# A change to a kernel

A Trainium2 kernel in raw Bass. Each change is traced through the code before it is run; then its result is given, and at the end why.

## The inputs

From the reference program:

~~~python
D_MODEL = 1024
BATCH = 1
SEQ = 256
DEPTH = 2
N_HEADS = 8
HEAD_DIM = 64
ATTN_WIDTH = N_HEADS * HEAD_DIM
ROT_DIM = HEAD_DIM // 4
ROPE_THETA = 500000.0
MOBA_BLOCK = 256
MOBA_TOPK = 3
Q_CHUNK = 32
CONV_WIDTH = D_MODEL // 2
CONV_KERNEL = 31
D_FF = 4 * D_MODEL
IN_COLS = 3 * ATTN_WIDTH + 2 * CONV_WIDTH + 2 * D_MODEL
DN_ALPHA = (2 * DEPTH) ** 0.25
DN_BETA = (8 * DEPTH) ** -0.25
ADA_SCALE = 0.1
LN_EPS = 1e-5
NEG_INF = -1e30
BLOCK = 128
A_HEADS = 8
A_PATTERNS = ((128, 1), (512, 4), (2048, 16))
A_WIDTH = A_HEADS * HEAD_DIM
B_HEADS = 4
B_QK_DIM = HEAD_DIM
B_V_DIM = 2 * HEAD_DIM
B_WIDTH = B_HEADS * B_V_DIM
C_HEADS = 8
C_Q_RANK = 768
C_KV_RANK = 256
C_NOPE = 64
C_ROPE = 32
C_V = 64
C_WIDTH = C_HEADS * C_V
ROPE_THETA_2 = 10000.0
REL_BUCKETS = 32
REL_MAX_DIST = 2048
IN_SIZES = (A_WIDTH, A_WIDTH, A_WIDTH,
            2 * B_HEADS * B_QK_DIM, 2 * B_HEADS * B_QK_DIM, B_WIDTH,
            C_Q_RANK, C_KV_RANK, C_ROPE)
N_BRANCH = 3
EPS = 1e-6
def setup_inputs(seed=0):
    out = dict(first_inputs(seed))
    for name, value in second_inputs(seed + 1).items():
        if name != "x":
            out[name + "_2"] = value
    return out
def setup_inputs(seed=0):
    import zlib
    import numpy as np
    out = dict(_drawn_inputs(seed))
    spreads = {}
    factors = {'conv_dw_b': 3.523,
     'conv_ln_g': 8.0,
     'conv_ln_b': 8.0,
     'lambda_q2_2': 3.32,
     'mla_q_norm_g_2': 8.0,
     'mla_kv_norm_g_2': 3.379}
    for name, (base, spread) in spreads.items():
        noise = np.random.default_rng([zlib.crc32(name.encode()), seed]).standard_normal(out[name].shape)
        drawn = base * np.exp(spread * noise) if base else spread * noise
        out[name] = __import__('jax').numpy.asarray(drawn.astype(out[name].dtype))
    for name, factor in factors.items():
        out[name] = (out[name] * factor).astype(out[name].dtype)
    return out
~~~

## The kernel

This version passes the check below. Parts that the changes do not touch are left out, as marked.

~~~python
from contextlib import ExitStack
import concourse.bass as bass
import numpy as np
from concourse import mybir
F32 = mybir.dt.float32
F32R = mybir.dt.float32r
I32 = mybir.dt.int32
ALU = mybir.AluOpType
ACT = mybir.ActivationFunctionType
AX = mybir.AxisListType.X
P = 128
SEQ = 256
TOKS = SEQ // P
D = 1024
DC = D // P
LAYERS = 2
NT = 512
KG = 2
RING = 4
HEADS, HD = 8, 64
AW = HEADS * HD
CONV_K = 31
CW = D // 2
# ... lines 24 to 31 left out
TRI = 3 * P
# ... lines 33 to 41 left out
class Pos:
    def __init__(self, k, *regs):
        self.k, self.regs = k, regs
    def __add__(self, j):
        return Pos(self.k + j, *self.regs)
    def over(self, n):
        assert all(step % n == 0 for _, step in self.regs)
        return Pos(self.k // n, *((r, step // n) for r, step in self.regs))
    def slot(self, n):
        assert all(step % n == 0 for _, step in self.regs)
        return self.k % n
    def count(self, extra=0, times=1):
        value = (self.k + extra) * times
        for r, step in self.regs:
            value = r * (step * times) + value
        return value
def twice(n, h=0):
    return Pos(2 * n.k + h, *((r, 2 * s) for r, s in n.regs))
def settle(eng, sem):
    eng.wait_ge(sem, 1)
class Weights:
    def __init__(self, nc, ctx, tag, dmas):
        sb = lambda n, dt: ctx.enter_context(nc.sbuf_tensor(f"{n}_{tag}", [P, RING, KG * NT], dt))
        sem = lambda n: ctx.enter_context(nc.semaphore(f"{n}_{tag}"))
        self.raw, self.hi, self.lo = sb("w_raw", F32), sb("w_hi", F32R), sb("w_lo", F32R)
        self.raw_in = [sem(f"w_raw_in{s}") for s in range(RING)]
        self.hi_done, self.lo_done, self.used = sem("w_hi_done"), sem("w_lo_done"), sem("w_used")
# ... lines 69 to 74 left out
        for place, src in parts:
            sp.dma_start(place(self.raw[:, s, :]), src).then_inc(self.raw_in[s], 16)
    def split_hi(self, act, pos, cols=KG * NT):
        s = pos.slot(RING)
        act.wait_ge(self.raw_in[s], pos.over(RING).count(1, 16 * self.dmas))
        act.wait_ge(self.used, pos.count(1))
        act.copy(self.hi[:, s, 0:cols], self.raw[:, s, 0:cols]).then_inc(self.hi_done, 1)
    def split_lo(self, dve, pos, cols=KG * NT):
        s = pos.slot(RING)
        dve.wait_ge(self.hi_done, pos.count(1))
        dve.tensor_tensor(self.lo[:, s, 0:cols], self.raw[:, s, 0:cols], self.hi[:, s, 0:cols].bitcast(F32),
                          ALU.subtract).then_inc(self.lo_done, 1)
    def multiply(self, pe, pos, lhs, k0, width, chunks, outs, first, last, tile_end=True,
                 vacant=None):
        s = pos.slot(RING)
        lhs_hi, lhs_lo = lhs
        pe.wait_ge(self.lo_done, pos.count(RING + 1))
        for tok, out in enumerate(outs):
            if vacant:
                vacant(tok)
            for c in range(chunks):
                a_hi = lhs_hi[:, k0 + c, tok * P:(tok + 1) * P]
                a_lo = lhs_lo[:, k0 + c, tok * P:(tok + 1) * P]
                w_hi = self.hi[:, s, c * width:(c + 1) * width]
                w_lo = self.lo[:, s, c * width:(c + 1) * width]
                pe.matmul(out, a_hi, w_hi, start=first and c == 0, stop=False)
                pe.matmul(out, a_hi, w_lo, start=False, stop=False)
                mm = pe.matmul(out, a_lo, w_hi, start=False, stop=last and c == chunks - 1)
            if last and tile_end and tok == 0:
                mm.then_inc(self.tile0_done, 1)
        mm.then_inc(self.used, 1)
# ... lines 106 to 112 left out
        self.bank = [ctx.enter_context(nc.psum_tensor(f"turn{b}_{tag}", [P, NT], F32)) for b in range(2)]
        sem = lambda n: ctx.enter_context(nc.semaphore(f"{n}_{tag}"))
# ... lines 115 to 118 left out
    def turn(self, pe, pos, parts):
        b = pos.slot(2)
        pe.wait_ge(self.free[b], pos.over(2).count(1))
        for rows, cols, src in parts:
            k = src.shape[0]
            if k == P:
                t = pe.transpose(self.bank[b][0:rows, cols], src, self.ident)
            else:
                t = pe.matmul(self.bank[b][0:rows, cols], src, self.ident[0:k, 0:k], start=True, stop=True)
        t.then_inc(self.full, 1)
    def taken(self, eng, pos):
        eng.wait_ge(self.free[pos.slot(2)], pos.over(2).count(2))
    def take(self, act, pos, out, rows=P, cols=NT, scale=1.0, view=None):
        b = pos.slot(2)
        act.wait_ge(self.full, pos.count(1))
        src = self.bank[b][0:rows, 0:cols]
        return act.activation(out, view(src) if view else src, ACT.Copy, scale=scale).then_inc(self.free[b], 1)
    def take_hi(self, act, pos, out, cols=NT, scale=1.0, view=None):
# ... lines 137 to 139 left out
        act.activation(out, view(src) if view else src, ACT.Copy, scale=scale).then_inc(self.hi, 1)
    def take_lo(self, dve, pos, split, out, hi, cols=NT, scale=1.0, view=None):
# ... lines 142 to 146 left out
class Heads:
    def __init__(self, nc, ctx, tag, score_banks, turn_banks):
        sb = lambda n, s: ctx.enter_context(nc.sbuf_tensor(f"{n}_{tag}", s, F32))
        sem = lambda n: ctx.enter_context(nc.semaphore(f"{n}_{tag}"))
# ... lines 151 to 159 left out
        self.S, self.T = score_banks, turn_banks
# ... lines 161 to 164 left out
    def scores(self, pe, n, turns, turn, packed):
        turns.taken(pe, turn)
        turns.taken(pe, turn + 1)
        pe.wait_ge(self.out_done, n.count(1))
        for h in range(2):
            if packed:
                q, k = (self.qkT[h * HD:(h + 1) * HD, x, 0:SEQ] for x in range(2))
            else:
                q, k = (self.qkT[0:QH, h, x * SEQ:(x + 1) * SEQ] for x in range(2))
            pe.matmul(self.S[h][:, 0:P], q[:, 0:P], k[:, 0:P], start=True, stop=True)
            mm = pe.matmul(self.S[h][:, P:TRI], q[:, P:SEQ], k[:, 0:SEQ], start=True, stop=True)
        mm.then_inc(self.scored, 1)
# ... lines 177 to 197 left out
    def turn(self, pe, n, h, ident):
        pe.wait_ge(self.p_ready, twice(n, h).count(1))
        for b in range(3):
            t = pe.transpose(self.T[h][:, b * P:(b + 1) * P], self.p[h][:, b * P:(b + 1) * P], ident)
        t.then_inc(self.pT_full, 1)
    def take(self, act, n, h):
        act.wait_ge(self.pT_full, twice(n, h).count(1))
        act.copy(self.pT[h][:, :], self.T[h][:, 0:TRI]).then_inc(self.pT_ready, 1)
# ... lines 206 to 213 left out
    def out_hi_part(self, act, n, out):
        act.wait_ge(self.out_full, n.count(1))
        act.copy(out, self.S[0][:, 0:SEQ]).then_inc(self.out_hi, 1)
    def out_lo_part(self, dve, n, out, hi):
        dve.wait_ge(self.out_hi, n.count(1))
        dve.tensor_tensor(out, self.S[0][:, 0:SEQ], hi.bitcast(F32), ALU.subtract).then_inc(self.out_done, 1)
# ... lines 220 to 230 left out
T_IN, T_FF = IN1 // NT, FF1 // NT
Q0, K0, V0, A0, G0 = (n * AW for n in range(5))
GA0 = 5 * AW
GC0 = GA0 + D
PAIRS = HEADS // 2
G_IN, G_SQ, G_HALF = T_IN * 4, 8, 4
G1 = G_IN + 2 * G_HALF + G_SQ + T_FF * 8
N_TILES = T_IN + 2 + 2 + 2 + T_FF
F_W, F_U, F_PAIR = 0, 2, 6
# ... lines 240 to 242 left out
F_H = F_U2 + 4
F_ALL = F_H + 2 * T_FF
# ... lines 245 to 250 left out
def first_block(nc, dr, x_res, ident, hide, ones, small):
    ctx = ExitStack()
    with ctx:
        sb = lambda n, s, dt=F32: ctx.enter_context(nc.sbuf_tensor(n, s, dt))
        sem = lambda n: ctx.enter_context(nc.semaphore(n))
        bank = lambda n: ctx.enter_context(nc.psum_tensor(n, [P, NT], F32))
        W = Weights(nc, ctx, "a", 1)
        prod = [bank(f"prod{t}_a") for t in range(TOKS)]
        acc = [bank(f"acc{n}_a") for n in range(4)]
        T = Turns(nc, ctx, "a", ident)
        H = Heads(nc, ctx, "a", acc[0:2], acc[2:4])
        uT = (sb("uT_hi", [P, DC, SEQ], F32R), sb("uT_lo", [P, DC, SEQ], F32R))
        aT = (sb("aT_hi", [P, 4, SEQ], F32R), sb("aT_lo", [P, 4, SEQ], F32R))
        cT = tuple(part[:, 0:4, :] for part in uT)
        proj = sb("proj", [P, TOKS, IN1])
        u_rows, y_rows = proj[:, :, 0:D], proj[:, :, 0:D]
        u2_rows, tmp_rows = proj[:, :, D:2 * D], proj[:, :, 2 * D:2 * D + NT]
# ... lines 268 to 285 stand in the diff
        ang, turns_k = sb("ang", [P, 2, TOKS, RH]), sb("turns_k", [P, 2, TOKS, RH])
        trig = sb("trig", [P, 2, TOKS, RH])
        rope_tmp = [sb(f"rope_tmp{n}", [P, TOKS, HEADS, RH]) for n in range(4)]
        stats, mv = sb("stats", [P, TOKS, 2, 6]), sb("mv", [P, TOKS, 2])
# ... lines 290 to 297 stand in the diff
        prod_free = [sem(f"prod_free{t}_a") for t in range(TOKS)]
        proj_in, glu_sig = sem("proj_in"), sem("glu_sig")
        conv_done, conv_mv, conv_rstd = sem("conv_done"), sem("conv_mv"), sem("conv_rstd")
# ... lines 301 to 319 stand in the diff
                                 .rearrange("a (c p) n -> p (a c) n", p=P)))
            sp.dma_start(c_col[:, :], dr["c"].rearrange("a (k p) -> p (a k)", p=P),
                         allow_slow_non_contiguous=True).then_inc(first_in, 16)
            sp.dma_start(pos_i[:, :], dr["positions"].rearrange("a (t p) -> p (a t)", p=P),
# ... lines 324 to 354 stand in the diff
                                else slice(f * NT, (f + 1) * NT))
                def down(f, pos):
# ... lines 357 to 366 left out
        def _(pool):
            def norm_rstd(n, ready, done, tok):
                pool.wait_ge(ready, n)
                pool.tensor_tensor(var_eps[:, tok:tok + 1], mv[:, tok, 1:2], eps, ALU.add)
                pool.drain()
                pool.tensor_tensor(rstd[:, tok:tok + 1], var_eps[:, tok:tok + 1], half_neg, ALU.pow).then_inc(done, 1)
            with pool.Fori(0, LAYERS) as l:
                settle(pool, x_ready)
                pool.wait_ge(x_ready, layer(l, 0, TOKS).count(1))
                ls = bass.ds(l, 1)
                pool.dma_start(conv_rows[0:CONV_K, :], dr["conv_dw_w"][ls].rearrange("a k c -> (a k) c")).then_inc(vec_in, 16)
# ... lines 378 to 387 stand in the diff
                        pool.wait_ge(u2_ready, layer(l, TOKS - 1, TOKS).count(1))
                        for n, name in enumerate(("ln_ffn_g", "ln_ffn_b")):
                            pool.dma_start(ln_vec[:, n, :], dr[name][ls, :].to_broadcast([P, D])).then_inc(vec_in, 16)
# ... lines 391 to 393 left out
        def _(act):
            def split(pos, n=4):
                for g in range(n):
                    W.split_hi(act, pos + g)
            def take_tile(tile, last_group, outs, func=ACT.Copy, scale=1.0, done=None):
# ... lines 399 to 416 stand in the diff
                    T.take(act, layer(l, F_W + n, F_ALL), conv_wT[:, 2 * n:2 * n + 2, :], cols=2 * (CONV_K + 1),
                           view=lambda s: s.rearrange("p (c k) -> p c k", c=2))
                for n in range(4):
                    T.take_hi(act, layer(l, F_U + n, F_ALL),
                              uT[0][:, 4 * (n % 2):4 * (n % 2) + 4, n // 2 * P:(n // 2 + 1) * P],
                              view=lambda s: s.rearrange("p (c t) -> p c t", c=4))
                with act.Fori(0, 4) as t:
                    split(Pos(4, (l, G1), (t, 4)), 3)
# ... lines 425 to 457 stand in the diff
                    act.activation(conv_sig[:, tok, :], conv_tok[:, tok, :], ACT.Tanh, scale=0.5).then_inc(conv_tanh, 1)
                for n in range(2):
                    T.take_hi(act, layer(l, F_CONV + n, F_ALL), cT[0][:, :, n * P:(n + 1) * P], scale=0.5,
                              view=lambda s: s.rearrange("p (c t) -> p c t", c=4))
                split(layer(l, G_IN + 2 * G_HALF, G1))
                for n in range(4):
                    T.take_hi(act, layer(l, F_M + n, F_ALL),
                              uT[0][:, 4 * (n // 2):4 * (n // 2) + 4, n % 2 * P:(n % 2 + 1) * P], scale=0.5,
                              view=lambda s: s.rearrange("p (c t) -> p c t", c=4))
# ... lines 467 to 469 left out
                for n in range(4):
                    T.take_hi(act, layer(l, F_U2 + n, F_ALL),
                              uT[0][:, 4 * (n % 2):4 * (n % 2) + 4, n // 2 * P:(n // 2 + 1) * P],
                              view=lambda s: s.rearrange("p (c t) -> p c t", c=4))
                at += 4
                def hidden(tile, last_group, fill):
# ... lines 476 to 478 left out
                    for tok in range(TOKS):
                        T.take_hi(act, fill + tok, aT[0][:, :, tok * P:(tok + 1) * P],
                                  view=lambda s: s.rearrange("p (c t) -> p c t", c=4))
                split(layer(l, at + 4, G1))
                hidden(layer(l, N_TILES - T_FF, N_TILES), layer(l, at + 3, G1), layer(l, F_H, F_ALL))
                with act.Fori(1, T_FF) as f:
                    split(Pos(at, (l, G1), (f, 8)))
                    split(Pos(at + 4, (l, G1), (f, 8)))
                    hidden(Pos(N_TILES - T_FF, (l, N_TILES), (f, 1)), Pos(at - 1, (l, G1), (f, 8)),
                           Pos(F_H, (l, F_ALL), (f, 2)))
        @block.vector
        def _(dve):
# ... lines 491 to 507 stand in the diff
                dve.scalar_tensor_tensor(out, scale, 1.0, x, ALU.add, ALU.mult)
                dve.drain()
                return dve.tensor_tensor(out, out, shift, ALU.add)
# ... lines 511 to 516 left out
            def normed(rows, tok, ready, n, g, b):
                dve.wait_ge(ready, n)
                dve.tensor_scalar(rows, rows, mv[:, tok, 0:1], rstd[:, tok:tok + 1], ALU.subtract, ALU.mult)
                dve.drain()
# ... lines 521 to 527 stand in the diff
            dve.wait_ge(c_tanh, 1)
# ... lines 529 to 534 stand in the diff
            for f in range(2):
                for tok in range(TOKS):
                    dve.tensor_scalar(ang[:, f, tok, :], freq[:, :], pos_f[:, tok:tok + 1], None, ALU.mult)
# ... lines 538 to 545 left out
            for part in TWO_PI_PARTS:
                dve.drain()
                dve.scalar_tensor_tensor(flat(ang), flat(turns_k), -part, flat(ang), ALU.mult, ALU.add)
            dve.drain()
            dve.tensor_scalar(ang[:, 0], ang[:, 0], 0.5 * np.pi, None, ALU.add)
# ... lines 551 to 562 stand in the diff
                split(layer(l, 0, G1))
                for n in range(4):
                    place = lambda p: p[:, 4 * (n % 2):4 * (n % 2) + 4, n // 2 * P:(n // 2 + 1) * P]
# ... lines 566 to 575 stand in the diff
                    dve.wait_ge(prod_free[tok], layer(l, 4, N_TILES).count(2))
                cos, sin = (trig[:, f].unsqueeze(2).to_broadcast([P, TOKS, HEADS, RH]) for f in range(2))
# ... lines 578 to 580 left out
                with dve.Fori(0, PAIRS) as t:
                    n = Pos(0, (l, PAIRS), (t, 1))
                    fill = Pos(F_PAIR, (l, F_ALL), (t, 4))
                    nxt = Pos(24, (l, G1), (t, 4))
# ... lines 585 to 590 left out
                    T.taken(dve, layer(l, F_W, F_ALL))
                    T.taken(dve, layer(l, F_W + 1, F_ALL))
                    dve.tensor_copy(conv_w[:, :], conv_wT[:, bass.ds(t, 1), :].rearrange("p a k -> p (a k)"))
# ... lines 594 to 604 stand in the diff
                                      conv_w[:, CONV_K:CONV_K + 1], ALU.mult, ALU.add)
                    dve.tensor_scalar(conv_acc[1][:, :], hpad[:, 1:1 + SEQ], conv_w[:, 1:2], None, ALU.mult)
# ... lines 607 to 611 left out
                    dve.drain()
                    dve.tensor_tensor(conv_acc[0][:, :], conv_acc[0][:, :], conv_acc[1][:, :], ALU.add)\
# ... lines 614 to 620 stand in the diff
                for tok in range(TOKS):
                    normed(conv_tok[:, tok, :], tok, conv_rstd, layer(l, tok, TOKS).count(1),
                           cln_vec[:, 0, :], cln_vec[:, 1, :]).then_inc(conv_y, 1)
                at = G_IN
                for j in range(2):
                    W.split_lo(dve, layer(l, at + 4 + 2 * j, G1))
                    W.split_lo(dve, layer(l, at + 5 + 2 * j, G1))
                    for tok in range(TOKS):
                        W.wait_tile(dve, tok, layer(l, T_IN + j, N_TILES), layer(l, at + 2 * j + 1, G1))
                        dve.scalar_tensor_tensor(y_rows[:, tok, j * NT:(j + 1) * NT],
                                                 proj[:, tok, GA0 + j * NT:GA0 + (j + 1) * NT], 1.0, prod[tok][:, :],
                                                 ALU.add, ALU.mult).then_inc(prod_free[tok], 1)
                for tok in range(TOKS):
                    dve.wait_ge(conv_tanh, layer(l, tok, TOKS).count(1))
                    dve.scalar_tensor_tensor(conv_tok[:, tok, :], conv_sig[:, tok, :], 1.0, conv_tok[:, tok, :],
                                             ALU.add, ALU.mult).then_inc(conv_ready, 1)
                for n in range(2):
                    place = lambda p: p[:, :, n * P:(n + 1) * P]
# ... lines 639 to 641 left out
                for j in range(2):
                    W.split_lo(dve, layer(l, at + 4 + 2 * j, G1))
                    W.split_lo(dve, layer(l, at + 5 + 2 * j, G1))
                    for tok in range(TOKS):
                        W.wait_tile(dve, tok, layer(l, T_IN + 2 + j, N_TILES), layer(l, at + 2 * j + 1, G1))
                        dve.scalar_tensor_tensor(tmp_rows[:, tok, :], proj[:, tok, GC0 + j * NT:GC0 + (j + 1) * NT],
                                                 1.0, prod[tok][:, :], ALU.add, ALU.mult).then_inc(prod_free[tok], 1)
                    dve.drain()
                    for tok in range(TOKS):
                        y = y_rows[:, tok, j * NT:(j + 1) * NT]
                        dve.tensor_tensor(y, y, tmp_rows[:, tok, :], ALU.add).then_inc(merged, 1)
                    dve.drain()
                for n in range(4):
                    place = lambda p: p[:, 4 * (n // 2):4 * (n // 2) + 4, n % 2 * P:(n % 2 + 1) * P]
# ... lines 656 to 662 left out
                def add_residual(j):
                    cols = slice(j * NT, (j + 1) * NT)
                    dve.drain()
                    for tok in range(TOKS):
# ... lines 667 to 673 stand in the diff
                        W.wait_tile(dve, tok, layer(l, T_IN + 4 + j, N_TILES), layer(l, at + 4 * j + 3, G1))
                        residual(j, tok, prod[tok][:, :], 0).then_inc(prod_free[tok], 1)
# ... lines 676 to 681 stand in the diff
                    modulate(u2_rows[:, tok, :], x_res[:, tok, :], ada_rest[:, 2, :], ada_rest[:, 1, :])\
                        .then_inc(u2_ready, 1)
                for n in range(4):
                    place = lambda p: p[:, 4 * (n % 2):4 * (n % 2) + 4, n // 2 * P:(n // 2 + 1) * P]
                    T.take_lo(dve, layer(l, F_U2 + n, F_ALL), layer(l, S_U2 + n, S_ALL), place(uT[1]), place(uT[0]),
                              view=lambda s: s.rearrange("p (c t) -> p c t", c=4))
                at += G_SQ
                def hidden(tile, fill, split_n):
# ... lines 690 to 693 left out
                    for tok in range(TOKS):
                        place = lambda p: p[:, :, tok * P:(tok + 1) * P]
                        T.take_lo(dve, fill + tok, split_n + tok, place(aT[1]), place(aT[0]),
                                  view=lambda s: s.rearrange("p (c t) -> p c t", c=4))
# ... lines 698 to 704 left out
                for j in range(2):
                    dve.wait_ge(W.used, layer(l, G1 - 3 + 2 * j, G1).count(RING + 1))
# ... lines 707 to 711 left out
                dve.wait_ge(vec_in, layer(l, 8, 8).count(0, 16))
                for tok in range(TOKS):
                    normed(x_res[:, tok, :], tok, ln_rstd, layer(l, TOKS + tok, 2 * TOKS).count(1),
                           ln_vec[:, 0, :], ln_vec[:, 1, :]).then_inc(x_ready, 1)
        @block.tensor
        def _(pe):
            def vacated(tile_n):
                return lambda tok: pe.wait_ge(prod_free[tok], tile_n.count(1))
            def tile(pos, tile_n, lhs, k0, groups, outs):
# ... lines 721 to 745 stand in the diff
                             conv_rows[:, (2 * n + c) * P:(2 * n + c + 1) * P]) for c in range(2)])
                for n in range(4):
                    pe.wait_ge(u_ready, layer(l, n // 2, TOKS).count(1))
                    rows_turn(layer(l, F_U + n, F_ALL), u_rows[:, n // 2, :], 4 * (n % 2))
                with pe.Fori(0, 4) as t:
# ... lines 751 to 779 stand in the diff
                    tile(layer(l, at + 2 * j, G1), layer(l, T_IN + j, N_TILES), aT, 0, 2, outs)
# ... lines 781 to 802 left out
                def hidden_turn(f, per):
                    for tok in range(TOKS):
                        pe.wait_ge(h_ready, Pos(tok, (l, TOKS * T_FF), *per(TOKS)).count(f * TOKS + 1))
# ... lines 806 to 864 left out
def second_block(nc, dr, scratch, x_res, ident, hide, ones, small):
    ctx = ExitStack()
    with ctx:
        sb = lambda n, s, dt=F32: ctx.enter_context(nc.sbuf_tensor(n, s, dt))
        sem = lambda n: ctx.enter_context(nc.semaphore(n))
        bank = lambda n: ctx.enter_context(nc.psum_tensor(n, [P, NT], F32))
        W = Weights(nc, ctx, "b", 2)
        prod = [bank(f"prod{t}_b") for t in range(TOKS)]
        acc = [bank(f"acc{n}_b") for n in range(4)]
        T = Turns(nc, ctx, "b", ident)
        H = Heads(nc, ctx, "b", acc[0:2], acc[2:4])
        uT = (sb("hT_hi", [P, DC, SEQ], F32R), sb("hT_lo", [P, DC, SEQ], F32R))
        aT = (sb("yaT_hi", [P, 4, SEQ], F32R), sb("yaT_lo", [P, 4, SEQ], F32R))
        bT = (sb("ybT_hi", [P, 4, SEQ], F32R), sb("ybT_lo", [P, 4, SEQ], F32R))
        cT = tuple(part[:, 0:4, :] for part in uT)
        proj = sb("proj_b", [P, TOKS, IN2])
# ... lines 881 to 907 left out
        mix_in, vec_in = sem("mix_g_in"), sem("vec_in_b")
# ... lines 909 to 918 left out
        def layer(r, const, per):
            return Pos(const, (r, per))
        def pair(l, n, *regs):
            return Pos(n, (l, PER), *regs)
# ... lines 923 to 940 left out
                def in_tile(t, pos):
                    for g in range(4):
                        rows(pos + g, ws["w_in"], g * KG * P, bass.ds(t * IN2_W, IN2_W), IN2_W)
# ... lines 944 to 1023 left out
            def split(pos, n, cols=KG * NT):
                for g in range(n):
                    W.split_hi(act, pos + g, cols)
            def take_tile(tile, last_group, outs, cols):
                for tok, out in enumerate(outs):
                    W.wait_tile(act, tok, tile, last_group)
                    act.copy(out, prod[tok][:, 0:cols]).then_inc(prod_free[tok], 1)
# ... lines 1031 to 1162 left out
            def split(pos, n, cols=KG * NT):
                for g in range(n):
                    W.split_lo(dve, pos + g, cols)
# ... lines 1166 to 1367 left out
            def vacated(tile_n):
                return lambda tok: pe.wait_ge(prod_free[tok], tile_n.count(1))
# ... lines 1370 to 1502 left out
def program(nc, dr, out, scratch, blocks=(1, 2)):
    with ExitStack() as ctx:
        sb = lambda n, s, dt=F32: ctx.enter_context(nc.sbuf_tensor(n, s, dt))
        x_res = sb("x_res", [P, TOKS, D])
        ident, hide = sb("ident", [P, P]), sb("hide", [P, TRI])
        ones, small = sb("ones", [P, P]), sb("small", [P, 3, 4])
# ... lines 1509 to 1534 left out
    pos = np.arange(SEQ)
# ... lines 1536 to 1565 left out
    arrays, dr = {}, {}
# ... lines 1567 to 1569 left out
        dr[name] = nc.dram_tensor(f"in_{name}_dram", a.shape, mybir.dt.from_np(a.dtype), kind="ExternalInput").ap()
# ... lines 1571 to 1575 left out
~~~

## The check

Each version is built for the chip and then run in the instruction-level simulator with its race detector on. The run must end, and the outputs must be finite and agree with the reference within bounds. A version can fail by a data race, a semaphore race, a deadlock, NaN or inf, wrong values, a read of memory that it has not written, or a refusal by the build. The simulator fills memory that was never written with NaN and refuses most reads of bytes that still belong to an earlier tile.

## Change 1, to the kernel above

~~~diff
--- before.py
+++ after.py
@@ -268,18 +268,19 @@
         conv_tok, conv_sig = proj[:, :, A0:A0 + CW], proj[:, :, G0:G0 + CW]
         r_rows, h_rows = proj[:, :, 2 * D + NT:3 * D], proj[:, :, 3 * D:3 * D + NT]
         ada_raw = sb("ada_raw", [P, 4, D])
-        ada_acc = sb("ada_acc", [P, D])
-        ada_b = proj[0:1, 1, GC0:GC0 + D]
+        ada_acc = proj[:, 0, 0:D]
+        ada_b = (sb("ada_b", [1, D])[:, :], proj[0:1, 1, 0:D])
         ada_first = sb("ada_first", [P, LAYERS, 2, D])
         ada_rest = sb("ada_rest", [P, 4, D])
         ln_vec = sb("ln_vec", [P, 2, D])
-        cln_vec = sb("cln_vec", [P, 2, CW])
+        cln_vec = ln_vec[:, 0, :].rearrange("p (n c) -> p n c", n=2)
         conv_rows = proj[0:CONV_K + 1, 0, GC0:GC0 + CW]
         conv_wT = sb("conv_wT", [P, 4, CONV_K + 1])
         conv_w = sb("conv_w", [P, CONV_K + 1])
         glu_rows = sb("glu_rows", [P, TOKS, P])
         hpad = sb("hpad", [P, CONV_K - 1 + SEQ])
         conv_acc = [sb(f"conv_acc{n}", [P, SEQ]) for n in range(2)]
+        c_wide = sb("c_wide", [P, DC, P])
         c_col, c_act = sb("c_col", [P, DC]), sb("c_act", [P, DC])
         pos_i, pos_f = sb("pos_i", [P, TOKS], I32), sb("pos_f", [P, TOKS])
         freq = sb("freq", [P, RH])
@@ -290,8 +291,9 @@
         var_eps, rstd = sb("var_eps", [P, TOKS]), sb("rstd", [P, TOKS])
         eps, half_neg = small[:, 0, 0:1], small[:, 2, 0:1]
         ada_in = [sem(f"ada_in{s}") for s in range(4)]
-        ada_used, ada_b_in, ada_acc_done, ada_summed, ada_taken = (
-            sem(n) for n in ("ada_used", "ada_b_in", "ada_acc_done", "ada_summed", "ada_taken"))
+        ada_used = [sem(f"ada_used{s}") for s in range(2)]
+        ada_b_in = [sem(f"ada_b_in{s}") for s in range(2)]
+        ada_acc_done, ada_summed, ada_taken = sem("ada_acc_done"), sem("ada_summed"), sem("ada_taken")
         first_in, freq_in, c_tanh, c_ready = sem("first_in"), sem("freq_in"), sem("c_tanh"), sem("c_ready")
         ang_ready, trig_ready = sem("ang_ready"), sem("trig_ready")
         vec_in, u_ready, u2_ready = sem("vec_in"), sem("u_ready"), sem("u2_ready")
@@ -301,19 +303,18 @@
         conv_y, conv_tanh, conv_ready = sem("conv_y"), sem("conv_tanh"), sem("conv_ready")
         merged, h_ready = sem("merged"), sem("h_ready")
         ln_stats, ln_rstd, x_ready = sem("ln_stats"), sem("ln_rstd"), sem("x_ready")
-        ADA_N = LAYERS * 2 * DC
+        ADA_N = LAYERS * 2
         def layer(r, const, per):
             return Pos(const, (r, per))
         block = ctx.enter_context(nc.Block())
         @block.sync
         def _(sp):
-            def ada_chunk(n, row, v, l):
-                sp.wait_ge(ada_used, n.count(1))
-                sp.dma_start(ada_raw[:, n.slot(4), :], dr["w_ada"][bass.ds(l, 1), row:row + P, bass.ds(v * D, D)]
+            def ada_chunk(n, used_n, row, l, cols):
+                sp.wait_ge(ada_used[n.slot(2)], used_n.count(1))
+                sp.dma_start(ada_raw[:, n.slot(4), :], dr["w_ada"][bass.ds(l, 1), row:row + P, cols]
                              .rearrange("a p n -> (a p) n")).then_inc(ada_in[n.slot(4)], 16)
-            def ada_bias(n, v, l):
-                sp.wait_ge(ada_summed, n.count(1))
-                sp.dma_start(ada_b[:, :], dr["b_ada"][bass.ds(l, 1), bass.ds(v * D, D)]).then_inc(ada_b_in, 16)
+            def ada_bias(place, l, cols):
+                sp.dma_start(ada_b[place], dr["b_ada"][bass.ds(l, 1), cols]).then_inc(ada_b_in[place], 16)
             def weights(pos, src, rows, col):
                 W.load(sp, pos, (lambda place: place.rearrange("p (c n) -> p c n", c=KG),
                                  src[:, rows if not isinstance(rows, int) else slice(rows, rows + KG * P), col]
@@ -324,31 +325,38 @@
                          allow_slow_non_contiguous=True).then_inc(first_in, 16)
             sp.dma_start(freq[:, :], dr["inv_freq"].to_broadcast([P, RH])).then_inc(freq_in, 16)
             with sp.Fori(0, LAYERS) as l:
-                with sp.Fori(0, 2) as v:
-                    n = Pos(0, (l, 2), (v, 1))
-                    ada_bias(n, v, l)
-                    for k in range(DC):
-                        ada_chunk(Pos(k, (l, 2 * DC), (v, DC)), k * P, v, l)
+                for v in range(2):
+                    sp.wait_ge(ada_summed, layer(l, 1 - v, 2).count(1))
+                    ada_bias(v, l, slice(v * D, (v + 1) * D))
+                for k in range(DC):
+                    for v in range(2):
+                        ada_chunk(layer(l, 2 * k + v, 2 * DC), layer(l, k, DC), k * P, l, slice(v * D, (v + 1) * D))
             with sp.Fori(0, LAYERS) as l:
                 ls = bass.ds(l, 1)
                 w_in, w_up, w_down = dr["w_in"][ls], dr["w_up"][ls], dr["w_down"][ls]
-                for g in range(4):
-                    weights(layer(l, g, G1), w_in, g * KG * P, slice(0, NT))
-                with sp.Fori(0, 4) as t:
-                    ada_bias(Pos(LAYERS * 2, (l, 4), (t, 1)), t + 2, l)
+                def in_tile(t, pos):
                     for g in range(4):
-                        weights(Pos(4 + g, (l, G1), (t, 4)), w_in, g * KG * P, bass.ds(t * NT + NT, NT))
-                        for k in (2 * g, 2 * g + 1):
-                            ada_chunk(Pos(ADA_N + k, (l, 4 * DC), (t, DC)), k * P, t + 2, l)
-                with sp.Fori(5, T_IN) as t:
-                    for g in range(4):
-                        weights(Pos(g, (l, G1), (t, 4)), w_in, g * KG * P, bass.ds(t * NT, NT))
+                        weights(pos + g, w_in, g * KG * P, bass.ds(t * NT, NT))
+                def ada_vector(t, n, chunk, used):
+                    sp.wait_ge(ada_summed, n.count(2))
+                    ada_bias(0, l, bass.ds(t * D + 2 * D, D))
+                    for k in range(DC):
+                        ada_chunk(chunk + k, used + k // 2, k * P, l, bass.ds(t * D + 2 * D, D))
+                with sp.Fori(0, T_IN - PAIRS + 1) as t:
+                    in_tile(t, Pos(0, (l, G1), (t, 4)))
+                with sp.Fori(0, PAIRS - 1) as t:
+                    in_tile(t + (T_IN - PAIRS + 1), Pos(4 * (T_IN - PAIRS + 1), (l, G1), (t, 4)))
+                    ada_vector(t, Pos(ADA_N, (l, 4), (t, 1)), Pos(ADA_N * DC, (l, 4 * DC), (t, DC)),
+                               Pos(LAYERS * DC, (l, 2 * DC), (t, DC // 2)))
                 at = G_IN
                 for w, groups in ((dr["w_attn_br"][ls], 2), (dr["w_conv_pw"][ls], 2), (dr["w_out"][ls], 4)):
                     for t in range(2):
                         for g in range(groups):
                             weights(layer(l, at, G1), w, g * KG * P, slice(t * NT, (t + 1) * NT))
                             at += 1
+                    if at == G_IN + G_HALF:
+                        ada_vector(3, layer(l, ADA_N + 3, 4), layer(l, (ADA_N + 3) * DC, 4 * DC),
+                                   layer(l, LAYERS * DC + 3 * DC // 2, 2 * DC))
                 def up(f, pos):
                     for g in range(4):
                         weights(pos + g, w_up, g * KG * P, bass.ds(f * NT, NT) if not isinstance(f, int)
@@ -378,10 +386,12 @@
                 pool.dma_start(conv_rows[CONV_K:CONV_K + 1, :], dr["conv_dw_b"][ls, :]).then_inc(vec_in, 16)
                 for n, name in enumerate(("conv_ln_g", "conv_ln_b")):
                     pool.dma_start(cln_vec[:, n, :], dr[name][ls, :].to_broadcast([P, CW])).then_inc(vec_in, 16)
+                for tok in range(TOKS):
+                    norm_rstd(layer(l, tok, TOKS).count(1), conv_mv, conv_rstd, tok)
+                settle(pool, conv_y)
+                pool.wait_ge(conv_y, layer(l, TOKS - 1, TOKS).count(1))
                 for n, name in enumerate(("ln_mix_g", "ln_mix_b")):
                     pool.dma_start(ln_vec[:, n, :], dr[name][ls, :].to_broadcast([P, D])).then_inc(vec_in, 16)
-                for tok in range(TOKS):
-                    norm_rstd(layer(l, tok, TOKS).count(1), conv_mv, conv_rstd, tok)
                 for m in range(2):
                     if m == 1:
                         settle(pool, u2_ready)
@@ -399,18 +409,17 @@
                 for tok, out in enumerate(outs):
                     W.wait_tile(act, tok, tile, last_group)
                     act.activation(out, prod[tok][:, :], func, scale=scale).then_inc(prod_free[tok], 1)
-            def ada_take(n, out):
-                act.wait_ge(ada_summed, n.count(2))
-                act.copy(out[:, 0:NT], acc[0][:, :])
-                act.copy(out[:, NT:D], acc[1][:, :]).then_inc(ada_taken, 1)
+            def ada_take(n, out, banks=acc[2:4]):
+                act.wait_ge(ada_summed, n.count(3))
+                act.copy(out[:, 0:NT], banks[0][:, :])
+                act.copy(out[:, NT:D], banks[1][:, :]).then_inc(ada_taken, 1)
             act.wait_ge(first_in, 32)
             act.activation(c_act[:, :], c_col[:, :], ACT.Tanh, scale=0.5).then_inc(c_tanh, 1)
             act.wait_ge(ang_ready, 1)
             act.activation(trig[:, :, :, :], ang[:, :, :, :], ACT.Sin).then_inc(trig_ready, 1)
             with act.Fori(0, LAYERS) as l:
-                with act.Fori(0, 2) as v:
-                    ada_take(Pos(0, (l, 2), (v, 1)), ada_first[:, bass.ds(l, 1), bass.ds(v, 1), :]
-                             .rearrange("p a b n -> p (a b n)"))
+                for n, v, banks in ((0, 1, acc[2:4]), (1, 0, acc[0:2])):
+                    ada_take(layer(l, n, 2), ada_first[:, bass.ds(l, 1), v, :].rearrange("p a n -> p (a n)"), banks)
             with act.Fori(0, LAYERS) as l:
                 split(layer(l, 0, G1))
                 for n in range(2):
@@ -425,33 +434,42 @@
                     take_tile(Pos(0, (l, N_TILES), (t, 1)), Pos(3, (l, G1), (t, 4)),
                               [proj[:, tok, bass.ds(t * NT, NT)] for tok in range(TOKS)])
                     split(Pos(7, (l, G1), (t, 4)), 1)
-                    ada_take(Pos(LAYERS * 2, (l, 4), (t, 1)), ada_rest[:, bass.ds(t, 1), :].rearrange("p a n -> p (a n)"))
                 split(layer(l, 20, G1), 3)
                 for tok in range(TOKS):
                     W.wait_tile(act, tok, layer(l, 4, N_TILES), layer(l, 19, G1))
                     act.activation(proj[:, tok, G0:G0 + CW], prod[tok][:, :], ACT.Tanh, scale=0.5)\
                        .then_inc(prod_free[tok], 1)
                 split(layer(l, 23, G1), 1)
-                with act.Fori(0, PAIRS) as t:
-                    n = Pos(0, (l, PAIRS), (t, 1))
-                    fill = Pos(F_PAIR, (l, F_ALL), (t, 4))
-                    nxt, this = Pos(24, (l, G1), (t, 4)), Pos(20, (l, G1), (t, 4))
+                def conv_take(t, fill):
+                    cols = bass.ds(t * P, P) if not isinstance(t, int) else slice(t * P, (t + 1) * P)
+                    T.take(act, fill + 3, conv_tok[:, :, cols], cols=SEQ, view=lambda s: s.rearrange("p (t c) -> p t c", t=TOKS))
+                def pair(t, first):
+                    per = (lambda c: ()) if first else (lambda c: ((t, c),))
+                    chunk = lambda a, n, at=0: a[..., at:at + n] if first else a[..., bass.ds(t * n + at, n)]
+                    n, fill = Pos(0, (l, PAIRS), *per(1)), Pos(F_PAIR, (l, F_ALL), *per(4))
+                    this, nt = Pos(20, (l, G1), *per(4)), Pos(5, (l, N_TILES), *per(1))
+                    nxt = this + 4
                     W.split_hi(act, nxt)
                     W.split_hi(act, nxt + 1)
+                    if not first:
+                        conv_take(t - 1, fill + (-4))
                     T.take(act, fill, H.qkT[:, 0, 0:SEQ], cols=SEQ)
                     T.take(act, fill + 1, H.qkT[:, 1, 0:SEQ], cols=SEQ)
                     T.take(act, fill + 2, hpad[:, CONV_K - 1:], cols=SEQ, scale=0.5)
-                    W.split_hi(act, nxt + 2)
                     for h in range(2):
                         H.exps(act, n, h)
+                    W.split_hi(act, nxt + 2)
+                    take_tile(nt, this + 3, [chunk(proj[:, tok, :], NT, GA0) for tok in range(TOKS)], ACT.Tanh, 0.5)
                     W.split_hi(act, nxt + 3)
-                    take_tile(Pos(5, (l, N_TILES), (t, 1)), this + 3,
-                              [proj[:, tok, bass.ds(t * NT + GA0, NT)] for tok in range(TOKS)], ACT.Tanh, 0.5)
                     for h in range(2):
                         H.take(act, n, h)
-                    H.out_hi_part(act, n, aT[0][:, bass.ds(t, 1), :].rearrange("p a s -> p (a s)"))
-                    T.take(act, fill + 3, conv_tok[:, :, bass.ds(t * P, P)], cols=SEQ,
-                           view=lambda s: s.rearrange("p (t c) -> p t c", t=TOKS))
+                    H.out_hi_part(act, n, aT[0][:, 0, :] if first else aT[0][:, bass.ds(t, 1), :].rearrange("p a s -> p (a s)"))
+                    ada_take(Pos(ADA_N, (l, 4), *per(1)), ada_rest[:, 0, :] if first else
+                             ada_rest[:, bass.ds(t, 1), :].rearrange("p a n -> p (a n)"))
+                pair(0, True)
+                with act.Fori(1, PAIRS) as t:
+                    pair(t, False)
+                conv_take(PAIRS - 1, layer(l, F_PAIR + 4 * (PAIRS - 1), F_ALL))
                 split(layer(l, G_IN + G_HALF, G1))
                 for tok in range(TOKS):
                     act.wait_ge(conv_y, layer(l, tok, TOKS).count(1))
@@ -491,17 +509,17 @@
             def split(pos):
                 for g in range(4):
                     W.split_lo(dve, pos + g)
-            def ada_chunk(n, vec, k):
+            def ada_chunk(l, k):
+                n = layer(l, 2 * k, 2 * DC)
                 raw = ada_raw[:, n.slot(4), :]
                 if k > 0:
                     dve.drain()
                 dve.wait_ge(ada_in[n.slot(4)], n.over(4).count(1, 16))
                 if k == 0:
-                    dve.wait_ge(ada_summed, vec.count(1))
-                    dve.tensor_scalar(ada_acc[:, :], raw, c_act[:, 0:1], None, ALU.mult).then_inc(ada_used, 1)
+                    dve.wait_ge(ada_summed, layer(l, 1, 2).count(1))
+                    dve.tensor_scalar(ada_acc, raw, c_act[:, 0:1], None, ALU.mult).then_inc(ada_used[0], 1)
                 else:
-                    dve.scalar_tensor_tensor(ada_acc[:, :], raw, c_act[:, k:k + 1], ada_acc[:, :],
-                                             ALU.mult, ALU.add).then_inc(ada_used, 1)
+                    dve.scalar_tensor_tensor(ada_acc, raw, c_act[:, k:k + 1], ada_acc, ALU.mult, ALU.add).then_inc(ada_used[0], 1)
                 if k == DC - 1:
                     dve.drain().then_inc(ada_acc_done, 1)
             def modulate(out, x, scale, shift):
@@ -521,7 +539,7 @@
                 dve.tensor_tensor(rows, rows, g, ALU.mult)
                 dve.drain()
                 return dve.tensor_tensor(rows, rows, b, ALU.add)
-            for s, n in ((W.lo_done, RING), (W.used, RING), (ada_used, 4), (ada_summed, 1), (x_ready, 1),
+            for s, n in ((W.lo_done, RING), (W.used, RING), (ada_used[0], 2), (ada_used[1], 2), (ada_summed, 2), (ada_taken, 2), (x_ready, 1),
                          (prod_free[0], 1), (prod_free[1], 1), (T.free[0], 1), (T.free[1], 1), (H.out_done, 1)):
                 dve.sem_inc(s, n)
             dve.memset(hpad[:, 0:CONV_K - 1], 0.0)
@@ -529,6 +547,10 @@
             dve.scalar_tensor_tensor(c_act[:, :], c_act[:, :], 1.0, c_col[:, :], ALU.add, ALU.mult)
             dve.drain()
             dve.tensor_scalar(c_act[:, :], c_act[:, :], 0.5, None, ALU.mult)
+            dve.drain()
+            for k in range(DC):
+                dve.tensor_scalar(c_wide[:, k, :], ones[:, :], c_act[:, k:k + 1], None, ALU.mult)
+            dve.drain().then_inc(c_ready, 1)
             dve.wait_ge(freq_in, 16)
             dve.tensor_copy(pos_f[:, :], pos_i[:, :])
             dve.drain()
@@ -551,12 +573,11 @@
             dve.drain()
             dve.tensor_scalar(flat(ang), flat(ang), PI_BELOW, -PI_BELOW, ALU.min, ALU.max).then_inc(ang_ready, 1)
             with dve.Fori(0, LAYERS) as l:
-                with dve.Fori(0, 2) as v:
-                    for k in range(DC):
-                        ada_chunk(Pos(k, (l, 2 * DC), (v, DC)), Pos(0, (l, 2), (v, 1)), k)
+                for k in range(DC):
+                    ada_chunk(l, k)
             with dve.Fori(0, LAYERS) as l:
                 first = lambda v: ada_first[:, bass.ds(l, 1), v, :].rearrange("p a n -> p (a n)")
-                dve.wait_ge(ada_taken, LAYERS * 2)
+                dve.wait_ge(ada_taken, ADA_N + 2)
                 for tok in range(TOKS):
                     dve.drain()
                     modulate(u_rows[:, tok, :], x_res[:, tok, :], first(1), first(0)).then_inc(u_ready, 1)
@@ -566,10 +587,7 @@
                     T.take_lo(dve, layer(l, F_U + n, F_ALL), layer(l, S_U + n, S_ALL), place(uT[1]), place(uT[0]),
                               view=lambda s: s.rearrange("p (c t) -> p c t", c=4))
                 with dve.Fori(0, 4) as t:
-                    for g in range(4):
-                        W.split_lo(dve, Pos(4 + g, (l, G1), (t, 4)))
-                        for k in (2 * g, 2 * g + 1):
-                            ada_chunk(Pos(ADA_N + k, (l, 4 * DC), (t, DC)), Pos(LAYERS * 2, (l, 4), (t, 1)), k)
+                    split(Pos(4, (l, G1), (t, 4)))
                 split(layer(l, 20, G1))
                 dve.wait_ge(trig_ready, 1)
                 for tok in range(TOKS):
@@ -594,11 +612,11 @@
                     dve.drain().then_inc(H.staged, 1)
                     W.split_lo(dve, nxt)
                     W.split_lo(dve, nxt + 1)
-                    W.split_lo(dve, nxt + 2)
                     for h in range(2):
                         H.lows(dve, n, h, HD ** -0.5, hide)
                     for h in range(2):
                         H.norm(dve, n, h)
+                    W.split_lo(dve, nxt + 2)
                     W.split_lo(dve, nxt + 3)
                     T.taken(dve, fill + 2)
                     dve.tensor_scalar(conv_acc[0][:, :], hpad[:, 0:SEQ], conv_w[:, 0:1],
@@ -614,7 +632,7 @@
                        .then_inc(conv_done, 1)
                     flat_t = lambda p: p[:, bass.ds(t, 1), :].rearrange("p a s -> p (a s)")
                     H.out_lo_part(dve, n, flat_t(aT[1]), flat_t(aT[0]))
-                dve.wait_ge(vec_in, layer(l, 6, 8).count(0, 16))
+                dve.wait_ge(vec_in, layer(l, 4, 8).count(0, 16))
                 T.taken(dve, layer(l, F_PAIR + 4 * PAIRS - 1, F_ALL))
                 for tok in range(TOKS):
                     mean_var(conv_tok[:, tok, :], tok, conv_mv)
@@ -667,7 +685,7 @@
                         dve.scalar_tensor_tensor(x_res[:, tok, cols], x_res[:, tok, cols], ALPHA, tmp_rows[:, tok, :],
                                                  ALU.mult, ALU.add)
                     dve.drain()
-                dve.wait_ge(ada_taken, Pos(LAYERS * 2 + 3, (l, 4)).count(1))
+                dve.wait_ge(ada_taken, Pos(ADA_N + 3, (l, 4)).count(3))
                 for j in range(2):
                     split(layer(l, at + 4 + 4 * j, G1))
                     for tok in range(TOKS):
@@ -676,6 +694,7 @@
                     add_residual(j)
                 for tok in range(TOKS):
                     mean_var(x_res[:, tok, :], tok, ln_stats)
+                dve.wait_ge(vec_in, layer(l, 6, 8).count(0, 16))
                 for tok in range(TOKS):
                     normed(x_res[:, tok, :], tok, ln_rstd, layer(l, tok, 2 * TOKS).count(1), ln_vec[:, 0, :], ln_vec[:, 1, :])
                     dve.drain()
@@ -721,25 +740,35 @@
                 for g in range(groups):
                     W.multiply(pe, pos + g, lhs, k0 + KG * g, NT, KG, outs, g == 0, g == groups - 1,
                                vacant=vacated(tile_n) if g == 0 else None)
-            def ada_sum(n):
-                pe.wait_ge(ada_acc_done, n.count(1))
-                pe.wait_ge(ada_b_in, n.count(1, 16))
-                for h in range(2):
-                    cols = slice(h * NT, (h + 1) * NT)
-                    pe.matmul(acc[h][:, :], ones[:, :], ada_acc[:, cols], start=True, stop=False)
-                    mm = pe.matmul(acc[h][:, :], ones[0:1, :], ada_b[:, cols], start=False, stop=True)
+            def ada_add_bias(place, n, banks):
+                pe.wait_ge(ada_b_in[place], n.count(1, 16))
+                for h, bank in enumerate(banks):
+                    mm = pe.matmul(bank[:, :], ones[0:1, :], ada_b[place][:, h * NT:(h + 1) * NT], start=False, stop=True)
                 mm.then_inc(ada_summed, 1)
+            def ada_product(chunk, step):
+                for k in range(DC):
+                    n = Pos(chunk.k + step * k, *chunk.regs)
+                    pe.wait_ge(ada_in[n.slot(4)], n.over(4).count(1, 16))
+                    for h in range(2):
+                        mm = pe.matmul(acc[2 + h][:, :], c_wide[:, k, :], ada_raw[:, n.slot(4), h * NT:(h + 1) * NT],
+                                       start=k == 0, stop=False)
+                    mm.then_inc(ada_used[n.slot(2)], 1)
             def rows_turn(pos, rows, chunk0):
                 T.turn(pe, pos, [(P, slice(c * P, (c + 1) * P), rows[:, (chunk0 + c) * P:(chunk0 + c + 1) * P])
                                  for c in range(4)])
             outs = [prod[tok][:, :] for tok in range(TOKS)]
             with pe.Fori(0, LAYERS) as l:
-                with pe.Fori(0, 2) as v:
-                    n = Pos(0, (l, 2), (v, 1))
-                    ada_sum(n)
-                    pe.wait_ge(ada_taken, n.count(1))
+                pe.wait_ge(c_ready, 1)
+                pe.wait_ge(ada_taken, layer(l, 0, 2).count(1))
+                ada_product(layer(l, 1, 2 * DC), 2)
+                ada_add_bias(1, layer(l, 0, 1), acc[2:4])
+                pe.wait_ge(ada_taken, layer(l, 1, 2).count(1))
+                pe.wait_ge(ada_acc_done, layer(l, 0, 1).count(1))
+                for h in range(2):
+                    pe.matmul(acc[h][:, :], ones[:, :], ada_acc[:, h * NT:(h + 1) * NT], start=True, stop=False)
+                ada_add_bias(0, layer(l, 0, 1), acc[0:2])
             with pe.Fori(0, LAYERS) as l:
-                pe.wait_ge(vec_in, layer(l, 6, 8).count(0, 16))
+                pe.wait_ge(vec_in, layer(l, 4, 8).count(0, 16))
                 for n in range(2):
                     T.turn(pe, layer(l, F_W + n, F_ALL),
                            [(P, slice(c * (CONV_K + 1), (c + 1) * (CONV_K + 1)),
@@ -751,29 +780,38 @@
                     for n in range(2, 4):
                         T.taken(pe, layer(l, F_U + n, F_ALL))
                     tile(Pos(0, (l, G1), (t, 4)), Pos(0, (l, N_TILES), (t, 1)), uT, 0, 4, outs)
-                    ada_sum(Pos(LAYERS * 2, (l, 4), (t, 1)))
-                    pe.wait_ge(ada_taken, Pos(LAYERS * 2, (l, 4), (t, 1)).count(1))
                 tile(layer(l, 16, G1), layer(l, 4, N_TILES), uT, 0, 4, outs)
-                with pe.Fori(0, PAIRS) as t:
-                    n = Pos(0, (l, PAIRS), (t, 1))
-                    fill = Pos(F_PAIR, (l, F_ALL), (t, 4))
-                    this = Pos(20, (l, G1), (t, 4))
-                    W.multiply(pe, this, uT, 0, NT, KG, outs, True, False, vacant=vacated(Pos(5, (l, N_TILES), (t, 1))))
+                def conv_turn(fill, n):
+                    pe.wait_ge(conv_done, n.count(1))
+                    T.turn(pe, fill + 3, [(P, slice(tok * P, (tok + 1) * P), conv_acc[0][:, tok * P:(tok + 1) * P])
+                                          for tok in range(TOKS)])
+                def pair(t, first):
+                    per = (lambda c: ()) if first else (lambda c: ((t, c),))
+                    n, fill = Pos(0, (l, PAIRS), *per(1)), Pos(F_PAIR, (l, F_ALL), *per(4))
+                    this, nt = Pos(20, (l, G1), *per(4)), Pos(5, (l, N_TILES), *per(1))
+                    ada = Pos(ADA_N, (l, 4), *per(1))
+                    W.multiply(pe, this, uT, 0, NT, KG, outs, True, False, vacant=vacated(nt))
                     W.multiply(pe, this + 1, uT, 2, NT, KG, outs, False, False)
+                    if not first:
+                        conv_turn(fill + (-4), n + (-1))
                     pe.wait_ge(H.staged, n.count(1))
                     rows = H.qk[:, 0:TOKS * 2 * P].rearrange("p (t x c) -> p t x c", t=TOKS, x=2)
                     for x in range(2):
                         T.turn(pe, fill + x, [(P, slice(tok * P, (tok + 1) * P), rows[:, tok, x, :]) for tok in range(TOKS)])
                     T.turn(pe, fill + 2, [(P, slice(tok * P, (tok + 1) * P), glu_rows[:, tok, :]) for tok in range(TOKS)])
+                    H.scores(pe, n, T, fill, True)
                     W.multiply(pe, this + 2, uT, 4, NT, KG, outs, False, False)
-                    H.scores(pe, n, T, fill, True)
                     W.multiply(pe, this + 3, uT, 6, NT, KG, outs, False, True)
+                    pe.wait_ge(ada_taken, ada.count(2))
                     for h in range(2):
                         H.turn(pe, n, h, ident)
                     H.mix(pe, n)
-                    pe.wait_ge(conv_done, n.count(1))
-                    T.turn(pe, fill + 3, [(P, slice(tok * P, (tok + 1) * P), conv_acc[0][:, tok * P:(tok + 1) * P])
-                                          for tok in range(TOKS)])
+                    ada_product(Pos(ADA_N * DC, (l, 4 * DC), *per(DC)), 1)
+                    ada_add_bias(0, Pos(LAYERS, (l, 4), *per(1)), acc[2:4])
+                pair(0, True)
+                with pe.Fori(1, PAIRS) as t:
+                    pair(t, False)
+                conv_turn(layer(l, F_PAIR + 4 * (PAIRS - 1), F_ALL), layer(l, PAIRS - 1, PAIRS))
                 pe.wait_ge(H.out_done, layer(l, PAIRS - 1, PAIRS).count(2))
                 at = G_IN
                 for j in range(2):
~~~

### Trace

1. Hunks in order.
- Buffers: `ada_acc` becomes `proj[:, 0, 0:D]`; `ada_b` becomes a pair (own [1,D] tensor, `proj[0:1, 1, 0:D]`); `cln_vec` becomes a view of `ln_vec[:, 0, :]`; new `c_wide` [P,8,128].
- Semaphores: `ada_used` and `ada_b_in` become pairs; `ADA_N` becomes 4.
- sync: interleaved chunks for both vectors, `in_tile`, `ada_vector` for the later four.
- gpsimd: conv `norm_rstd` and a `conv_y` wait now precede the `ln_mix` loads.
- scalar: `ada_take` gets banks; `conv_take` moves one pair later; the first pair is peeled.
- vector: `ada_chunk` for v=0 only; initial counts; `c_wide`; `vec_in` thresholds.
- tensor: `ada_product`, `ada_add_bias`, `conv_turn`, reordered `pair`.

2. Space per partition: removed `ada_acc` 4096 and `cln_vec` 4096; added `ada_b[0]` 4096 (a one-row tensor still reserves its bytes) and `c_wide` 4096. Growth is zero. PSUM stays at 2 prod + 4 acc + 2 turn banks.

3. Setup counters. DVE gives `ada_summed` 2, `ada_taken` 2, each `ada_used` 2. PE at l=0 waits `ada_taken` 1 and then 2; both are met by the initial 2. The v=1 bias raises `ada_summed` to 3, the v=0 bias to 4. ACT waits `count(3)`: 3 for (v=1, acc[2:4]) and 4 for (v=0, acc[0:2]), raising `ada_taken` to 3 and 4. At l=1 PE waits 3 and 4, ACT 5 and 6, and the final values are 6 and 6. Banks and vectors agree on both engines.

4. Can a bias or `ada_acc` be overwritten early? At l=1 sync waits 4 for place 0 and 3 for place 1; those are the values after the matching matmuls of l=0. DVE at k=0 waits 2, then 4, so `ada_acc` is free. `ada_b_in[s]` has one DMA in flight at a time, with thresholds 16 and 32.

5. Raw slots. Setup chunk n = 16l+2k+v, slot n%4. v=0 goes through slots 0,2 to DVE; v=1 through 1,3 to PE. Sync waits `ada_used[v] >= 8l+k+1`: k=0 and 1 pass on the initial 2, while k=2 needs 3, the first use. The last, l=1 k=7, waits 16. Each ends at 18. Readers use `n.over(4).count(1, 16)`, the same n.

6. Later chunks: n = 32+32l+8t+k, and sync waits `ada_used[k%2] >= 17+16l+4t+k//2`. n=32 reuses slot 0 from n=28, the fifteenth even chunk, whose use gives 17. n=34 needs 18, met by n=30. Vector 3 uses 56 and 28, continuing 32+24 and 16+12. Could DVE and PE increments of `ada_used[0]` meet one wait in either order? PE reaches its first even increment after `ada_acc_done` of l=1, which DVE raises after all its chunks. Ordered.

7. `c_wide`: DVE drains after the 0.5 scaling, writes eight blocks, and a drain raises `c_ready`; PE waits it before the first use. `lhsT` [128,128] with equal columns gives the sum of c·w on every row. Each bank gets `start=k == 0`, then accumulates, then the bias; the two groups are in different banks, so the Trainium skill's PSUM page, on a `first_mm` clearing a whole bank, raises no clash.

8. Does `u_rows` overwrite `ada_acc` or `ada_b[1]` while PE reads? DVE waits `ada_taken` ADA_N+2 = 6, which follows the last take and so both matmuls. `conv_rows` starts at column 3584, outside 0:1024.

9. `cln_vec` inside `ln_vec`. At l=1 gpsimd waits `x_ready` 3, the initial 1 plus two final norms, so the old `ln_ffn` reads are over. Four DMAs give `vec_in` 64+128l; PE and DVE wait exactly that, and no later DMA can fill the count because `ln_mix` is issued only after `conv_y` 2l+2. That increment sits on the last add of each conv norm, whose earlier gain read was drained. The new DVE wait for 96+128l stands before the first `ln_mix` norm. gpsimd does the conv rstd before it waits for `conv_y`, so there is no cycle.

10. Pair counters. At t=0, l=0: PE waits `ada_taken` `ada.count(2)` = 6; bias threshold (2+1)·16 = 48; `ada_summed` goes to 7; ACT waits 4+3 = 7; `ada_taken` is 7. At t=1 PE waits 7; at t=3 it waits 9 and the take gives 10. DVE's later wait is 7+3 = 10. For l=1, t=0: 10 and 11. Sync waits 6+4l+t before each `ada_b[0]` load, after the former vector's matmul. All agree.

11. Does `ada_product` overwrite acc[2:4], which are `H.T`, too soon? `H.turn` fills them, ACT's `H.take` copies to pT, and `H.mix` stands between on PE; mix lies in left-out lines, but it multiplies by pT, so it has to follow those copies. The next pair's `H.turn` is behind the `ada_taken` wait. FFN use follows `u2_ready`, and DVE raises that after waiting 10.

12. Delayed conv. In pair t≥1 PE issues fill−1, fill, fill+1, fill+2, and ACT takes them in that order. t=1: `fill + (-4)` has k=2, plus 3 is 5, slot 1; 5//2+2 = 4 equals 9//2 of the old position. `n + (-1)` counts 4l+t, the previous conv. Could ACT overwrite `hpad` before the previous conv has read it? The `hpad` take follows `conv_take`, which needs the PE turn, which needs `conv_done`. `conv_acc` is rewritten only after `T.taken(dve, fill + 2)`, later than the conv turn. The last conv uses position 6+12+3 = 21, the one DVE waits for.

13. Deadlock search. Sync loads tiles 0–5 (groups 0–23), then tile 6+t before vector t. Pair t needs splits of 24+4t…27+4t: loaded before the vector. Vector t stalls at k=4 until PE's product at the end of pair t; PE needs no later weight there. Pair 3 needs groups 36–39: `w_attn_br`, after which `at` = 40 = G_IN+G_HALF starts vector 3. Within a pair: scores wait on two takes and old `out_done`; ACT exps then release split nxt+2, which needs this+2, issued after scores; DVE norms before taking nxt+2; PE's turn needs only those norms and the earlier ada take. The tile take needs this+3, issued before the turn. No cycle shows.

14. Peeled indices: `GA0:GA0+512` at t=0, ds(t·512+2560) after; `aT[0][:, 0, :]`, `ada_rest[:, 0, :]`; `conv_take(t - 1)` writes column 0 at t=1. The `conv_tok` column t−1 was consumed by the staging of pair t−1. Shapes match.

15. No fault was met. The riskiest new access is PE's `ada_product` into acc[2:4], closed by `pe.wait_ge(ada_taken, ada.count(2))` and the mix before it; next is `cln_vec` in `ln_vec`, closed by the `conv_y` wait. The remaining risk is in left-out `Heads` lines. The forecast is that the version passes.

Verdict before the run: it passes the check (chance of passing: 85 in 100).

### Result

The version passed the check.

## Why change 1 passed

A near version deadlocked:

~~~text
DeadlockException: Deadlock detected!
simulate(): machine quiescent with 11 timeline(s) still parked — deadlock:
  Core 0: ACT waits for SP, SP waits for PE, PE waits for ACT.
  The program has branches, so an instruction said to be still to come may never run.
  Core 0: ACT is stuck at I-986 (RegisterAlu, just before kernel.py:81): w_raw_in0_a (Sem102) is 96 and must be >= 112. SP I-249 (DMACopy, kernel.py:76) adds 16 on each pass of its loop, and SP is stuck in that loop at I-8532; 9 more instructions would add to it.
[cut]
~~~

From that version to this one:

~~~diff
--- before.py
+++ after.py
@@ -335,16 +335,18 @@
                 ls = bass.ds(l, 1)
                 w_in, w_up, w_down = dr["w_in"][ls], dr["w_up"][ls], dr["w_down"][ls]
-                with sp.Fori(0, T_IN - PAIRS) as t:
+                def in_tile(t, pos):
                     for g in range(4):
-                        weights(Pos(g, (l, G1), (t, 4)), w_in, g * KG * P, bass.ds(t * NT, NT))
-                with sp.Fori(0, PAIRS) as t:
-                    for g in range(4):
-                        weights(Pos(4 * (T_IN - PAIRS) + g, (l, G1), (t, 4)), w_in, g * KG * P,
-                                bass.ds(t * NT + (T_IN - PAIRS) * NT, NT))
-                    sp.wait_ge(ada_summed, Pos(ADA_N, (l, 4), (t, 1)).count(2))
+                        weights(pos + g, w_in, g * KG * P, bass.ds(t * NT, NT))
+                def ada_vector(t, n, chunk, used):
+                    sp.wait_ge(ada_summed, n.count(2))
                     ada_bias(0, l, bass.ds(t * D + 2 * D, D))
                     for k in range(DC):
-                        ada_chunk(Pos(ADA_N * DC + k, (l, 4 * DC), (t, DC)),
-                                  Pos(LAYERS * DC + k // 2, (l, 2 * DC), (t, DC // 2)), k * P, l, bass.ds(t * D + 2 * D, D))
+                        ada_chunk(chunk + k, used + k // 2, k * P, l, bass.ds(t * D + 2 * D, D))
+                with sp.Fori(0, T_IN - PAIRS + 1) as t:
+                    in_tile(t, Pos(0, (l, G1), (t, 4)))
+                with sp.Fori(0, PAIRS - 1) as t:
+                    in_tile(t + (T_IN - PAIRS + 1), Pos(4 * (T_IN - PAIRS + 1), (l, G1), (t, 4)))
+                    ada_vector(t, Pos(ADA_N, (l, 4), (t, 1)), Pos(ADA_N * DC, (l, 4 * DC), (t, DC)),
+                               Pos(LAYERS * DC, (l, 2 * DC), (t, DC // 2)))
                 at = G_IN
                 for w, groups in ((dr["w_attn_br"][ls], 2), (dr["w_conv_pw"][ls], 2), (dr["w_out"][ls], 4)):
@@ -353,4 +355,7 @@
                             weights(layer(l, at, G1), w, g * KG * P, slice(t * NT, (t + 1) * NT))
                             at += 1
+                    if at == G_IN + G_HALF:
+                        ada_vector(3, layer(l, ADA_N + 3, 4), layer(l, (ADA_N + 3) * DC, 4 * DC),
+                                   layer(l, LAYERS * DC + 3 * DC // 2, 2 * DC))
                 def up(f, pos):
                     for g in range(4):
~~~

The place most easily broken is the order in which sync queues weight tiles against ada chunks. In pair t, ACT begins with `W.split_hi(act, nxt)`, group 24+4t, while `ada_product` stands at the end of PE's pair. Vector t's k=4 chunk waits for `ada_used` 19+4t at l=0. PE raises that only in this product, so groups 24+4t to 27+4t must be queued first. `in_tile(t + (T_IN - PAIRS + 1), …)` before `ada_vector(t, …)` does this for t=0 to 2. For pair 3, `if at == G_IN + G_HALF:` places vector 3 after groups 36 to 39.

The near version loaded tile 5+t, groups 20+4t to 23+4t, before vector t. Its message fits: `w_raw_in0_a` at 96 means six slot-0 loads, every fourth group from 0 to 20, and 112 is group 24, pair 0's `nxt`. Sync is likely held at k=4 of vector 0 (19 wanted, 18 there). PE is likely held at `T.turn(pe, fill + 2, …)`, which needs `T.free[0]` at 5 and has 4 until ACT takes `fill`. The message names the ACT, SP and PE cycle but not those two waits.

The deciding rule comes from the code: a queue issues in order, so a load cannot stand behind a wait that depends on it.

The trace in hindsight. Step 13 decided it: tile 6+t is queued before vector t, and pair 3's groups 36–39 come before vector 3. The near version's deadlock shows that this order matters.

Recounted and right: `ada_taken` 6 after setup and 10 after l=0; `ada_used` 18 after setup, 17 wanted by n=32; `vec_in` 64+128l and 96+128l; the last conv turn at 21.

Steps 11 and 14 rested on left-out lines: `H.mix`, the FFN's use of the banks, and the staging that reads `conv_tok`. The pass settles these for the simulator; no chip run is shown.

To carry over. When loads for two consumers share one in-order DMA queue and one load waits on a consumer, check that every load which that consumer's chain of engines needs first is queued ahead of that wait, on the first trip and the last.
